# A change to a kernel

A Trainium2 kernel in raw Bass. Each change is traced through the code before it is run; then its result is given, and at the end why.

## The inputs

From the reference program:

~~~python
D_MODEL = 1024
BATCH = 1
SEQ = 256
DEPTH = 2
DEC_BATCH = 1
DEC_SEQ = 512
PAST_LEN = 128
F32 = jnp.float32
NORM_EPS = 1e-6
HEAD_DIM = 64
ROT_DIM = HEAD_DIM // 4
ROPE_THETA = 500000.0
A_PATTERNS = ((128, 1), (512, 4), (2048, 16))
A_GROUPS = len(A_PATTERNS)
A_HEADS = 6
A_WIDTH = A_HEADS * HEAD_DIM
A_QKV = A_GROUPS * A_WIDTH
B_HEADS = 4
B_HEAD_DIM = 128
B_WIDTH = B_HEADS * B_HEAD_DIM
B_CONV = 3
B_CHUNK = 64
C_HEADS = 4
C_QK_DIM = HEAD_DIM
C_V_DIM = 2 * C_QK_DIM
C_QK_WIDTH = C_HEADS * 2 * C_QK_DIM
C_WIDTH = C_HEADS * C_V_DIM
C_QBLK = 128
N_BRANCH = 3
BRANCH_WIDTH = A_WIDTH + B_WIDTH + C_WIDTH
D_FF = -(-8 * D_MODEL // (3 * 256)) * 256
IN_SPLITS = (A_QKV, A_QKV, A_QKV, B_WIDTH, B_WIDTH, B_WIDTH, 4 * B_HEADS,
             C_QK_WIDTH, C_QK_WIDTH, C_WIDTH, N_BRANCH * D_MODEL)
IN_COLS = sum(IN_SPLITS)
IN_OFFSETS = tuple(int(v) for v in np.cumsum(IN_SPLITS)[:-1])
kernel_name = "hybrid_dilated_mlstm_diffattn_encoder"
def setup_inputs(seed: int = 0) -> dict:
    key = jax.random.key(seed)
    ks = jax.random.split(key, 24)
    def nrm(k, shape, scale):
        return jax.random.normal(k, shape, F32) * scale
    def gain(k, shape):
        return 1.0 + 0.05 * jax.random.normal(k, shape, F32)
    forget_mask = jnp.array([0.0, 1.0, 0.0, 1.0], F32)[None, :, None]
    forget_init = jnp.linspace(3.0, 6.0, B_HEADS, dtype=F32)[None, None, :]
    return {
        "x_prompt": nrm(ks[0], (BATCH, SEQ, D_MODEL), 1.0),
        "x_sample": nrm(ks[1], (DEC_BATCH, DEC_SEQ, D_MODEL), 1.0),
        "norm1_g": gain(ks[2], (DEPTH, D_MODEL)),
        "w_in": nrm(ks[3], (DEPTH, D_MODEL, IN_COLS), D_MODEL ** -0.5),
        "a_qn_g": gain(ks[4], (DEPTH, HEAD_DIM)),
        "a_kn_g": gain(ks[5], (DEPTH, HEAD_DIM)),
        "b_conv_w": nrm(ks[6], (DEPTH, B_CONV, B_WIDTH), B_CONV ** -0.5),
        "b_conv_b": nrm(ks[7], (DEPTH, B_WIDTH), 0.02),
        "b_wq": nrm(ks[8], (DEPTH, B_HEADS, B_HEAD_DIM, B_HEAD_DIM), B_HEAD_DIM ** -0.5),
        "b_wk": nrm(ks[9], (DEPTH, B_HEADS, B_HEAD_DIM, B_HEAD_DIM), B_HEAD_DIM ** -0.5),
        "b_gate_bias": nrm(ks[10], (DEPTH, 4, B_HEADS), 0.1) + forget_mask * forget_init,
        "b_hn_g": gain(ks[11], (DEPTH, B_WIDTH)),
        "c_qn_g": gain(ks[12], (DEPTH, C_QK_DIM)),
        "c_kn_g": gain(ks[13], (DEPTH, C_QK_DIM)),
        "c_lambda": nrm(ks[14], (DEPTH, 4, C_QK_DIM), 0.1),
        "c_hn_g": gain(ks[15], (DEPTH, C_V_DIM)),
        "w_branch": nrm(ks[16], (DEPTH, BRANCH_WIDTH, D_MODEL), B_WIDTH ** -0.5),
        "w_out": nrm(ks[17], (DEPTH, D_MODEL, D_MODEL), D_MODEL ** -0.5),
        "norm2_g": gain(ks[18], (DEPTH, D_MODEL)),
        "w_ffn_in": nrm(ks[19], (DEPTH, D_MODEL, 2 * D_FF), D_MODEL ** -0.5),
        "w_ffn_out": nrm(ks[20], (DEPTH, D_FF, D_MODEL), D_FF ** -0.5),
    }
def setup_inputs(seed=0):
    import zlib
    import numpy as np
    out = dict(_drawn_inputs(seed))
    spreads = {}
    factors = {'a_qn_g': 8.0, 'a_kn_g': 8.0}
    for name, (base, spread) in spreads.items():
        noise = np.random.default_rng([zlib.crc32(name.encode()), seed]).standard_normal(out[name].shape)
        drawn = base * np.exp(spread * noise) if base else spread * noise
        out[name] = jnp.asarray(drawn.astype(out[name].dtype))
    for name, factor in factors.items():
        out[name] = (out[name] * factor).astype(out[name].dtype)
    return out
~~~

## The kernel

This version passes the check below. Parts that the changes do not touch are left out, as marked.

~~~python
from contextlib import ExitStack
import concourse.bass as bass
from concourse import mybir
import numpy as np
F32 = mybir.dt.float32
F32R = mybir.dt.float32r
ALU = mybir.AluOpType
ACT = mybir.ActivationFunctionType
AX_X = mybir.AxisListType.X
P = 128
D = 1024
KD = D // P
DEPTH = 2
SEQS = ((0, 2), (2, 4))
NT = 6
TOK = NT * P
HALF_TOK = TOK // 2
BANKS = 3
HALVES = tuple(slice(q * HALF_TOK, (q + 1) * HALF_TOK) for q in range(2))
EPS = 1e-6
HD = 64
ROT = 8
A_H = 6
A_G = 3
A_W = A_H * HD
A_DIL = (1, 4, 16)
B_H = 4
B_W = B_H * P
C_H = 4
C_W = C_H * P
D_FF = 2816
FF_TILES = D_FF // P
GROUPS = FF_TILES // 2
IN_COLS = 3 * A_G * A_W + 3 * B_W + 16 + 3 * C_W + 3 * D
COL_B = 3 * A_G * A_W
COL_BG = COL_B + 3 * B_W
COL_C = COL_BG + 16
COL_GATE = COL_C + 3 * C_W
MIX_ROWS = ((0, 3), (3, 4), (7, 4))
RAW = 3
SLOTS = 3
GSLOTS = 5
PSLOTS = 3
SUB = 1024
OUT_PART = A_W + 2 * A_H
# ... lines 46 to 66 left out
CHUNKS = chunk_list()
FIRST_SUB = [sum(len(s) for _, s in CHUNKS[:c]) for c in range(len(CHUNKS) + 1)]
C_BC, C_BG, C_BVO, C_C, C_BRANCH, C_OUT = 9, 10, 11, 15, 22, 26
C_GATE = (13, 14, 18, 19, 20, 21)
FFN_SUB0 = FIRST_SUB[-1]
WOUT = [(3, 0), (4, 0), (3, 1), (4, 1), (5, 0), (5, 1), (0, 0), (0, 1), (1, 0), (2, 0), (1, 1), (2, 1)]
FFN_TILES = (3, 4, 5, 0, 1, 2)
# ... lines 74 to 89 left out
GAP_A, GAP_B, GAP_C, ROUND = (1, 2, 4, 2.5), (4, 4, 6), 4, 0.45
# ... lines 91 to 120 left out
PREPS, UNITS, A_ORDER = prep_list()
LAST_USE = [1 + max(u for u, x in enumerate(UNITS) if p in x[3]) for p in range(len(PREPS))]
# ... lines 123 to 150 left out
def mask_of(g, s, t):
    if g == 0:
        return slice(0, 3, 2) if t == 0 else slice(1, 4, 2) if t == SEQS[s][1] - 1 else slice(1, 3)
    m = {(1, 1): 4, (1, 0): 5, (2, 1): 6, (2, 0): 7}[g, s]
    return slice(m, m + 1)
B_UNITS = [(s, h) for s in range(2) for h in range(B_H)]
# ... lines 157 to 172 left out
C_HEADS = [(s, h) for s in (1, 0) for h in range(C_H)]
C_UNITS = [(H, t) for H, (s, h) in enumerate(C_HEADS) for t in range(SEQS[s][1])]
C_LAST = [max(u for u, x in enumerate(C_UNITS) if x[0] == H) for H in range(len(C_HEADS))]
def c_folds(H):
    return [("c_fold", H, i) for i in ((0, 1) if SEQS[C_HEADS[H][0]][1] == 4 else (2,))]
C_FOLDS = [f for H in range(len(C_HEADS)) for f in c_folds(H)]
# ... lines 179 to 198 left out
def side_order():
    order = list(A_ORDER) + [(("a_merge", 0), 5)]
    for t in range(NT):
        order += [(("a_merge", t + 1), 0)] if t + 1 < NT else []
        order.append((("turn", 0, t), 6))
    order += b_order() + [(("turn_load", 1, 0), 0), (("turn_load", 1, 1), 0)] + c_order()
    order.insert(3, (("c_lambda",), 0))
    return order
def dense_cost(s):
    if s[0] == "piece":
        return 3.9 if s[1] < 9 else 5.2
    if s[0] == "turn":
        return 0.8
    if s[0] == "turn_load":
        return 0
    if s[0] == "branch":
        return 0.5 * MIX_ROWS[s[1]][1]
    return 3.9
def side_needs(s):
    kind = s[0]
    if kind == "a_load":
        return ("piece", 3 * PREPS[s[1]][0] + 3, 1) if PREPS[s[1]][0] < 2 else ("bc", 1, 1)
    if kind == "b_rows":
        return ("bg", 1)
    if kind == "c_fold":
        return ("piece", C_C + 2, NT - 1)
    if kind == "c_norm" and s[1] >= 4:
        return ("c_flip", s[1] - 4)
    return None
def dense_of(steps):
    return [s for s in steps if s[0] in ("piece", "bc", "bg", "gate", "branch", "turn", "wout")]
def tile_of(m):
    return m if m < NT else FFN_TILES[m - NT]
# ... lines 232 to 289 left out
STEPS = schedule()
DENSE = dense_of(STEPS)
INDEX = {s: n for n, s in enumerate(DENSE)}
DONE_AT = [1 + max(n for s, n in INDEX.items() if chunk_of(s)[0] == c) for c in range(len(CHUNKS))]
STAGED = [s for s in DENSE if s[0] in ("piece", "bc", "bg", "gate")]
STAGE = {s: m for m, s in enumerate(STAGED)}
FLIP_BANK = [s for s in STEPS if s[0] in ("c_fold", "c_flip")]
MIXES = {s: i for i, s in enumerate([s for s in DENSE if s[0] == "branch"])}
MIX_LAST = len(MIXES) - 2 * KD
MIX_LIST = list(MIXES)
HEADS = {s: i for i, s in enumerate([s for s in STAGED if s[0] == "piece" and (
    s[1] % 3 < 2 if s[1] < 9 else s[1] in (C_C, C_C + 1))])}
PLAIN = {s: i for i, s in enumerate([s for s in STAGED if s not in HEADS])}
def split_plan():
    plan = {}
    for c in range(2, len(CHUNKS)):
        before = [s for s in DENSE[DONE_AT[c - 2]:] if chunk_of(s)[0] == c - 1]
        before = [s for s in before if INDEX[s] < min(n for x, n in INDEX.items() if chunk_of(x)[0] == c)]
        subs = list(range(FIRST_SUB[c], FIRST_SUB[c + 1]))
        for j, n in enumerate(subs):
            plan.setdefault(before[j * len(before) // len(subs)], []).append((c, n))
    return plan
SPLITS = split_plan()
class Tally:
    def __init__(self, eng, sem):
        self.eng, self.sem, self.n, self.base = eng, sem, 0, 0
    def __call__(self, ins):
        ins.then_inc(self.sem, 1)
        self.n += 1
    def wait(self):
        self.eng.wait_ge(self.sem, self.base + self.n)
    def link(self, ins):
        self(ins)
        self.wait()
def build(nc, io):
    ctx = ExitStack()
    with ctx:
        def sb(name, shape, dt=F32):
            return ctx.enter_context(nc.sbuf_tensor(name, shape, dt))
        def sem(name):
            s = ctx.enter_context(nc.semaphore(name))
            sems.append(s)
            return s
        sems = []
        def dram(name, shape):
            return nc.dram_tensor(name, shape, F32, kind="Internal").ap()
# ... lines 336 to 342 left out
        nmx_d = dram("nmx_d", (2, B_H, TOK))
        gate_t = dram("gate_t", (3, D, TOK))
        mix_t = dram("mix_t", (D, TOK))
        x_save = dram("x_save", (TOK, D))
        xh, xl = sb("xh", [P, KD, TOK], F32R), sb("xl", [P, KD, TOK], F32R)
        wh, wl = sb("wh", [P, 2, 4, SUB], F32R), sb("wl", [P, 2, 4, SUB], F32R)
        oh, ol = sb("oh", [P, 4, TOK], F32R), sb("ol", [P, 4, TOK], F32R)
        wraw = sb("wraw", [P, RAW, SUB])
        ident = sb("ident", [P, P])
        masks = sb("masks", [P, 8, P])
        rope = sb("rope", [P, 4, 16])
        wide = sb("wide", [P, D])
        stage = sb("stage", [P, SLOTS, 512])
        eps = sb("eps", [P, 1])
        a_gain = sb("a_gain", [P, 2, HD])
# ... lines 358 to 372 left out
        ps = ctx.enter_context(nc.psum_tensor("ps", [P, 8, 512], F32))
        used = {}
        def area(phase, n):
            at = used.get(phase, 0)
            used[phase] = at + n
            assert at + n <= arena_floats, (phase, at + n)
            return arena[:, at:at + n]
# ... lines 380 to 421 left out
        stage_rows = stage[:, :, :].rearrange("p r n -> p (r n)")
        gated = [stage_rows[:, i * HALF_TOK:(i + 1) * HALF_TOK] for i in range(GSLOTS - 1)] + [area("c", HALF_TOK)]
        part_mix = [c_in_at[:, 0:HALF_TOK], c_in_at[:, 512:512 + HALF_TOK], area("c", HALF_TOK)]
        turn_in = wide[:, :].rearrange("p (r n) -> p r n", r=2)
# ... lines 426 to 429 left out
        gain2_in = sem("gain2_in")
        w_in_s = [sem(f"w_loaded{r}") for r in range(RAW)]
        w_hi = sem("w_hi")
        w_lo = sem("w_lo")
        d_done = sem("d_done")
        act_staged = sem("act_staged")
        mixed = sem("mixed")
        stored = [sem(f"stored{i}") for i in range(SLOTS)]
        mix_stored = [sem(f"mix_stored{i}") for i in range(GSLOTS)]
        gate_in = [sem(f"gate_in{i}") for i in range(GSLOTS)]
        part_in = [sem(f"part_in{i}") for i in range(PSLOTS)]
        act_c, dve_c = sem("act_chain"), sem("dve_chain")
# ... lines 442 to 458 left out
        b_cin, b_win, b_vin = sem("b_cin"), sem("b_win"), sem("b_vin")
        b_conv, b_exp, b_u_s, b_qk, b_qke, b_dg, b_dec, b_sc, b_wt, b_nd, b_h, b_sq, b_ssq, b_rs, b_fin = (
            sem("b_" + x) for x in ("conv", "exp", "u", "qk", "qke", "dg", "dec", "sc", "wt", "nd", "h", "sq",
                                    "ssq", "rs", "fin"))
# ... lines 463 to 472 left out
        c_fl, c_fhi, c_flo = sem("c_fl"), sem("c_fhi"), sem("c_flo")
        r_hi, r_lo = sem("r_hi"), sem("r_lo")
        x_new = sem("x_new")
        f_in, f_ex, f_hf, f_hi, f_lo, f_out, f_add, f_ch = (
            sem("f_" + x) for x in ("in", "ex", "hf", "hi", "lo", "out", "add", "ch"))
        A_STORES, cnt = [], [0, 0]
        for u, (g, s, t, _) in enumerate(UNITS):
# ... lines 480 to 488 left out
        FREED = []
        for n, s in enumerate(DENSE):
# ... lines 491 to 495 left out
            elif kind == "branch":
                FREED.append((mixed, MIXES[s] + 1))
            elif kind == "turn":
                FREED.append((t_lo, NT * s[1] + s[2] + 1))
            else:
                FREED.append((x_new, WOUT.index(s[1:]) + 1))
        def decay(n, d, j):
            if d == 0:
                at = sum(n - i for i in range(j)) * P
                dm = b_d[:, 0, at:at + (n - j) * P]
                return dm, dm[:, 0:P]
            at = sum(i + 1 for i in range(j)) * P
            dm = b_d[:, 1, at:at + (j + 1) * P]
            return dm, dm[:, j * P:(j + 1) * P]
        def score_bank(nk, h):
            per = 4 // nk
            at = 512 * (nk * (h % 2) + h // 2 // per) + P * nk * (h // 2 % per)
            return side[:, at:at + nk * P]
        def turned(nk):
            return 0 if nk == 2 else 1024
        def unit_out(u):
            return 1536 if len(UNITS[u][3]) == 2 else 1024
        AT_TURN, AT_OUT, AT_FOLD = 1024, 1536, 2048
        def flip_bank_free(eng, step):
            before = [s[0] for s in FLIP_BANK[:FLIP_BANK.index(step)]]
            if "c_fold" in before:
                eng.wait_ge(c_qkt, before.count("c_fold"))
            if "c_flip" in before:
                eng.wait_ge(c_flo, before.count("c_flip"))
        def mix_rows(hi, d):
            return (xh if hi else xl)[:, d, :] if d < 4 else (oh if hi else ol)[:, d - 4, :]
        def ps_bank(n):
            return ps[:, n % BANKS, :]
        start = ctx.enter_context(nc.semaphore("start"))
        with nc.Block() as block:
            @block.sync
            def _(sp):
                sp.dma_start(ident[:, :], io["t_ident"]).then_inc(start, 16)
                sp.dma_start(masks[:, :, :], io["t_masks"]).then_inc(start, 16)
                sp.dma_start(rope[:, :, :], io["t_rope"]).then_inc(start, 16)
                xp = io["x_prompt"].rearrange("b (t p) d -> p (b t) d", p=P)
                xs = io["x_sample"].rearrange("b (t p) d -> p (b t) d", p=P)
                sp.dma_start(x[:, 0:2, :], xp).then_inc(start, 16)
                sp.dma_start(x[:, 2:NT, :], xs).then_inc(start, 16)
                sp.wait_ge(start, 80)
            @block.vector
            def _(dve):
                dve.memset(eps[:, :], EPS)
        with nc.Fori(0, DEPTH) as layer:
            with nc.Block() as block:
# ... lines 546 to 552 left out
                def in_sub(a):
                    return FFN_SUB0 + 10 + 6 * (a - 2)
                def out_sub(a):
                    return FFN_SUB0 + 14 + 6 * (a - 1)
                def ffn(step_in, step_out, eng, tallies=()):
                    step_in(0, 0, FFN_SUB0, 0, "first")
                    step_in(0, 1, FFN_SUB0 + 4, 1, "second")
                    step_out(0, 0, FFN_SUB0 + 8, 0, "body")
# ... lines 561 to 572 left out
                    step_in(0, GROUPS - 1, in_sub(GROUPS - 1), 0, "body")
                    step_out(0, GROUPS - 2, out_sub(GROUPS - 2), 1, "before last")
                    step_out(0, GROUPS - 1, out_sub(GROUPS - 2) + 2, 0, "last")
                @block.sync
                def _(sp):
                    bc = lambda ap: ap.partition_broadcast(P)
                    sp.dma_start(wide[:, :], bc(io["norm1_g"][layer])).then_inc(gain1_in, 16)
                    sp.dma_start(a_gain[:, 0, :], bc(io["a_qn_g"][layer])).then_inc(a_gain_in, 16)
                    sp.dma_start(a_gain[:, 1, :], bc(io["a_kn_g"][layer])).then_inc(a_gain_in, 16)
                    def small_loads():
                        sp.dma_start(c_gain[:, 0, :], bc(io["c_qn_g"][layer])).then_inc(const_in, 16)
                        sp.dma_start(c_gain[:, 1, :], bc(io["c_kn_g"][layer])).then_inc(const_in, 16)
                        sp.dma_start(c_hgain[:, :], bc(io["c_hn_g"][layer])).then_inc(const_in, 16)
                        sp.dma_start(gate_bias[0:4, :], io["b_gate_bias"][layer].rearrange("k h -> h k"),
                                     allow_slow_non_contiguous=True
                                     ).then_inc(const_in, 16)
                        for j in range(3):
                            sp.dma_start(conv_w[:, j, :], io["b_conv_w"][layer, j].rearrange("(h c) -> c h", c=P),
                                         allow_slow_non_contiguous=True
                                         ).then_inc(const_in, 16)
                        sp.dma_start(conv_b[:, :], io["b_conv_b"][layer].rearrange("(h c) -> c h", c=P),
                                     allow_slow_non_contiguous=True
                                     ).then_inc(const_in, 16)
                        sp.dma_start(lam_c[:, :], io["t_lam"][layer]).then_inc(const_in, 16)
                    for c, (kind, subs) in enumerate(CHUNKS):
                        if c == 2:
                            small_loads()
                        if c == 3:
                            sp.dma_start(x_save.rearrange("(t p) d -> p t d", p=P), x).then_inc(x_saved, 16)
                        for j, (src, k0, nk, col, w) in enumerate(subs):
                            n = FIRST_SUB[c] + j
                            if n >= RAW:
                                sp.wait_ge(w_lo, n - RAW + 1)
                            sp.dma_start(wraw[:, n % RAW, 0:nk * w].rearrange("p (k n) -> p k n", k=nk),
                                         w_of[src][layer, :, k0:k0 + nk, col:col + w]
                                         ).then_inc(w_in_s[n % RAW], 16)
                    def sp_in(i, a0, base, par, kind):
                        for j in range(4):
                            r = (base + j) % RAW
                            sp.wait_ge(w_lo, 12 * i + (base + j - RAW + 1))
                            sp.dma_start(wraw[:, r, :].rearrange("p (k n) -> p k n", k=KD),
                                         w_gu[layer, j % 2, 2 * (2 * i + a0) + j // 2]).then_inc(w_in_s[r], 16)
                    def sp_out(i, a0, base, par, kind):
                        for j in range(2):
                            r = (base + j) % RAW
                            sp.wait_ge(w_lo, 12 * i + (base + j - RAW + 1))
                            sp.dma_start(wraw[:, r, :], w_dn[layer, 2 * (2 * i + a0) + j]).then_inc(w_in_s[r], 16)
                    ffn(sp_in, sp_out, sp)
                    sp.wait_ge(x_saved, 16)
                @block.gpsimd
                def _(pool):
                    def wait_stage(m):
                        for i in range(SLOTS):
                            cnt = (m + SLOTS - i) // SLOTS
                            if cnt:
                                pool.wait_ge(stored[i], 16 * cnt)
                    def store_staged(step):
                        m = STAGE[step]
                        slot = stage[:, m % SLOTS, :]
                        if step in HEADS:
                            pool.wait_ge(h_ready, HEADS[step] + 1)
                        else:
                            pool.wait_ge(act_staged, PLAIN[step] + 1)
                        if step[0] == "bg":
                            dst, src = gates_b[:, HALVES[step[1]]], slot[0:16, 0:HALF_TOK]
                        elif step[0] == "gate":
                            _, b, d, q = step
                            dst, src = gate_t[b, d * P:(d + 1) * P, HALVES[q]], slot[:, 0:HALF_TOK]
                        elif step[0] == "bc":
                            _, h, q = step
                            dst, src = conv_in[h * P:(h + 1) * P, HALVES[q]], slot[:, 0:HALF_TOK]
                        else:
                            c, t = step[1:]
                            rows = slice(t * P, (t + 1) * P)
                            if c < 9:
                                dst, src = qkv_a[rows, c % 3, c // 3, :], slot[:, 0:A_W]
                            elif c < C_C:
                                dst = b_vo[rows, c - C_BVO].rearrange("p h e -> p (h e)")
                                src = slot[:, 0:B_W]
                            else:
                                dst, src = qkv_c[rows, c - C_C, :], slot[:, 0:C_W]
                        pool.dma_start(dst, src).then_inc(stored[m % SLOTS], 16)
                        if m == len(STAGED) - 1:
                            wait_stage(m)
                            for i in range(GSLOTS - 2):
                                load_gate(i)
                    parts = []
                    def first_parts(ready):
                        while len(parts) < PSLOTS - 1 and 2 * len(parts) + 1 <= ready:
                            load_part(len(parts))
                            parts.append(ready)
                    def wait_mix_stored(i):
                        pool.wait_ge(mix_stored[i % GSLOTS], 16 * (i // GSLOTS + 1))
                    def load_gate(i):
                        _, b, d, q = MIX_LIST[i]
                        if i - GSLOTS >= MIX_LAST:
                            pool.wait_ge(r_lo, i - GSLOTS - MIX_LAST + 1)
                        elif i >= GSLOTS:
                            wait_mix_stored(i - GSLOTS)
                        elif i == GSLOTS - 1:
                            pool.wait_ge(b_dec, len(B_UNITS))
                        pool.dma_start(gated[i % GSLOTS], gate_t[b, d * P:(d + 1) * P, HALVES[q]]
                                       ).then_inc(gate_in[i % GSLOTS], 16)
                    def load_part(j):
                        _, b, d, q = MIX_LIST[MIX_LAST + j]
                        if j < 2:
                            pool.wait_ge(c_tr, len(C_FOLDS))
                        if j >= PSLOTS:
                            pool.wait_ge(mixed, MIX_LAST + j - PSLOTS + 1)
                        wait_mix_stored(MIXES["branch", 1, d, q])
                        pool.dma_start(part_mix[j % PSLOTS], mix_t[d * P:(d + 1) * P, HALVES[q]]
                                       ).then_inc(part_in[j % PSLOTS], 16)
                    def mix(step):
                        _, b, d, q = step
                        i = MIXES[step]
                        if i == MIX_LAST:
                            first_parts(2 * KD)
                            pool.wait_ge(d_done, INDEX["turn", 1, NT - 1] + 1)
                            pool.dma_start(wide[:, :], io["norm2_g"][layer].partition_broadcast(P)
                                           ).then_inc(gain2_in, 16)
                        if b < 2:
                            pool.wait_ge(mixed, i + 1)
                            if b:
                                wait_mix_stored(MIXES["branch", 0, d, q])
                            add = {"accum_op": ALU.add} if b else {}
                            pool.dma_start(mix_t[d * P:(d + 1) * P, HALVES[q]], gated[i % GSLOTS], **add
                                           ).then_inc(mix_stored[i % GSLOTS], 16)
                        if i + GSLOTS - 2 < len(MIXES):
                            load_gate(i + GSLOTS - 2)
                        if b == 1:
                            first_parts(i - 2 * KD - 3)
                        if b < 2:
                            return
                        j = i - MIX_LAST
                        if j + PSLOTS - 1 < 2 * KD:
                            load_part(j + PSLOTS - 1)
                        if KD <= j < KD + NT:
                            t = FFN_TILES[j - KD]
                            if j == KD:
                                pool.wait_ge(c_flo, len(C_HEADS))
                            pool.dma_start(x[:, t, :], x_save[t * P:(t + 1) * P, :]).then_inc(x_back, 16)
                    loads = [0, 0, 0]
                    def load_prep(p):
                        g, s, tq, tk = PREPS[p]
                        r = p % 3
                        if p == 0:
                            pool.wait_ge(n_xn, NT)
                            pool.wait_ge(x_saved, 16)
                            pool.wait_ge(n_lo, NT)
                        if p >= 3:
                            pool.wait_ge(a_tr, p - 2)
                            pool.wait_ge(a_pv, LAST_USE[p - 3])
                        if p % len(PREPS) == 0 or PREPS[p - 1][0] != g:
# ... lines 726 to 746 left out
                    def store_unit(u):
                        g, s, t, _ = UNITS[u]
                        pool.wait_ge(a_ov, u + 1)
                        for p0, m, row, step in token_rows(g, s, t, False):
                            pool.dma_start(parts_a[row:row + step * (m - 1) + 1:step, g, :], a_o[p0:p0 + m, u % 2, :]
                                           ).then_inc(a_stored[u % 2], 16)
                    def load_merge(t):
                        if t == 0:
                            for i in range(2):
                                pool.wait_ge(a_stored[i], 16 * A_STORES[-1][i])
                        if t >= 2:
                            pool.wait_ge(m_out, t - 1)
                        pool.dma_start(m_in[:, t % 2, :, :], parts_a[t * P:(t + 1) * P, :, :]
                                       ).then_inc(m_loaded[t % 2], 16)
                    def load_conv(u):
                        s, h = B_UNITS[u]
                        t0, n = SEQS[s]
                        if u:
                            pool.wait_ge(b_conv, u)
                        pool.dma_start(b_c[:, 1:1 + n * P], conv_in[h * P:(h + 1) * P, t0 * P:(t0 + n) * P]
                                       ).then_inc(b_cin, 16)
                    def load_decay(u):
                        s, h = B_UNITS[u]
                        t0, n = SEQS[s]
                        if u >= 2:
                            pool.wait_ge(b_dec, u - 1)
                        pool.dma_start(b_nb[:, u % 2, :, 0:n * P], nmx_d[:, h, t0 * P:(t0 + n) * P].partition_broadcast(P)
                                       ).then_inc(b_nbin[u % 2], 16)
                    def load_vo(u):
                        s, h = B_UNITS[u]
                        t0, n = SEQS[s]
                        rows = slice(t0 * P, (t0 + n) * P)
                        pool.dma_start(b_v[:, 0:n, 0:P], b_vo[rows, 0, h, :].rearrange("(t p) e -> p t e", p=P)
                                       ).then_inc(b_vin, 16)
                        pool.dma_start(b_og[:, 0:n, :], b_vo[rows, 1, h, :].rearrange("(t p) e -> p t e", p=P)
                                       ).then_inc(b_vin, 16)
                    def load_c(H):
                        s, h = C_HEADS[H]
                        t0, n = SEQS[s]
                        rows = slice(t0 * P, (t0 + n) * P)
                        if H == 0:
                            pool.wait_ge(b_dec, len(B_UNITS))
                            wait_stage(STAGE["piece", C_C + 2, NT - 1])
                        else:
                            pool.wait_ge(c_tr, C_FOLDS.index(c_folds(H - 1)[-1]) + 1)
                        for i in range(2):
                            pool.dma_start(c_in[:, i, 0:n, :], qkv_c[rows, i, h * P:(h + 1) * P].rearrange(
                                "(t p) e -> p t e", p=P)).then_inc(c_lin, 16)
                    def load_cv(H):
                        s, h = C_HEADS[H]
                        t0, n = SEQS[s]
                        rows = slice(t0 * P, (t0 + n) * P)
                        if H == 0:
                            pool.wait_ge(b_qk, len(B_UNITS))
                        if H >= 2:
                            pool.wait_ge(c_pv, C_LAST[H - 2] + 1)
                        pool.dma_start(c_v[:, H % 2, 0:n, :], qkv_c[rows, 2, h * P:(h + 1) * P].rearrange(
                            "(t p) e -> p t e", p=P)).then_inc(c_vin[H % 2], 16)
                    def load_turn(b, t):
                        if b == 1 and t == 0:
                            pool.wait_ge(b_store, 16 * len(B_UNITS))
                        if t >= 2:
                            pool.wait_ge(d_done, INDEX["turn", b, t - 2] + 1)
                        pool.dma_start(turn_in[:, t % 2, :], o_tok[t * P:(t + 1) * P, :]).then_inc(t_in[t % 2], 16)
                    for step in STEPS:
                        kind = step[0]
                        if step in STAGE:
                            store_staged(step)
                        elif step in MIXES:
                            mix(step)
                        if kind == "a_load":
# ... lines 818 to 866 left out
                        elif kind == "c_fold":
                            H = step[1]
                            if step[2] and H + 1 < len(C_HEADS):
                                load_c(H + 1)
                        elif kind == "c_out":
                            if step[1] in C_LAST and C_LAST.index(step[1]) + 2 < len(C_HEADS):
                                load_cv(C_LAST.index(step[1]) + 2)
                        elif kind == "turn_load":
                            load_turn(*step[1:])
                    for sem_, total in [(a_loaded[i], loads[i]) for i in range(3)] + [
# ... lines 877 to 879 left out
                            (gain2_in, 1), (x_back, NT)] + [
                            (s_, (len(MIXES) - i + GSLOTS - 1) // GSLOTS) for i, s_ in enumerate(gate_in)] + [
                            (s_, (2 * KD - i + PSLOTS - 1) // PSLOTS) for i, s_ in enumerate(part_in)]:
                        pool.wait_ge(sem_, 16 * total)
                @block.scalar
                def _(act):
                    chain = Tally(act, act_c)
                    nc.scalar.preload_act_table_set("natural_log_exp_and_others")
                    def split(c, n):
                        half, j = c % 2, n - FIRST_SUB[c]
                        w = CHUNKS[c][1][j][2] * CHUNKS[c][1][j][4]
                        act.wait_ge(w_in_s[n % RAW], 16 * (n // RAW + 1))
                        if c >= 2:
                            act.wait_ge(d_done, DONE_AT[c - 2])
                        act.activation(wh[:, half, j, 0:w], wraw[:, n % RAW, 0:w], ACT.Copy).then_inc(w_hi, 1)
                    def rstd(out, ss, n):
                        chain.link(act.activation(out, ss, ACT.Ln, scale=1.0 / n, bias=eps[:, 0:1]))
                        return act.activation(out, out, ACT.Exp, scale=-0.5)
                    def sigmoid(x, src):
                        chain.link(act.activation(x, src, ACT.Exp, scale=-1.0))
                        chain.link(act.activation(x, x, ACT.Ln, bias=1.0))
                        return act.activation(x, x, ACT.Exp, scale=-1.0)
                    def rms(m):
                        t = tile_of(m)
                        if m >= NT:
                            act.wait_ge(x_new, WOUT.index((t, 1)) + 1)
                        if m >= 2:
                            act.wait_ge(n_xn, m - 1)
                        s = norm_s[:, m % 2, :]
                        chain.link(act.activation(x_sq, x[:, t, :], ACT.Square, accum_out=s[:, 0:1]))
                        rstd(s[:, 1:2], s[:, 0:1], D).then_inc(n_rstd, 1)
                    def norm(m):
                        t = tile_of(m)
                        act.wait_ge(n_tr, m + 1)
                        act.activation(xh[:, :, t * P:(t + 1) * P],
                                       side[:, 1024 * (m % 2):1024 * (m % 2) + 1024].rearrange("p (k n) -> p k n", k=KD),
                                       ACT.Copy).then_inc(n_hi, 1)
                    def stage_slot(step):
                        m = STAGE[step]
                        if m >= SLOTS:
                            act.wait_ge(stored[m % SLOTS], 16 * (m // SLOTS))
                        return stage[:, m % SLOTS, :]
                    def dense(step):
                        n = INDEX[step]
# ... lines 924 to 948 left out
                        elif kind == "branch" and step[1] == 2:
                            i = MIXES[step]
                            act.wait_ge(mixed, i + 1)
                            act.activation(mix_rows(True, step[2])[:, HALVES[step[3]]], gated[i % GSLOTS], ACT.Copy
                                           ).then_inc(r_hi, 1)
                        elif kind == "turn":
# ... lines 955 to 960 left out
                    def side_step(step):
# ... lines 962 to 1017 left out
                        elif kind == "b_decay":
# ... lines 1019 to 1022 left out
                            for d in range(2):
                                for j in range(n):
# ... lines 1025 to 1030 left out
                                    if d == 1 and j > 0:
                                        ins = act.activation(dm[:, 0:j * P], bank[:, 0:j * P], ACT.Exp, bias=g)
                            ins.then_inc(b_dec, 1)
                        elif kind == "b_out":
                            u = step[1]
# ... lines 1036 to 1044 left out
                        elif kind == "c_fold":
                            _, H, part = step
                            n = SEQS[C_HEADS[H][0]][1]
                            if H == 0:
                                act.wait_ge(b_sc, len(B_UNITS))
                            act.wait_ge(c_tr, C_FOLDS.index(step) + 1)
                            if part != 1:
                                ins = act.activation(c_qt[:, H % 2, 0:n * P], side[:, AT_FOLD:AT_FOLD + n * P], ACT.Copy,
# ... lines 1053 to 1078 left out
                        elif kind == "c_norm":
                            H = step[1]
# ... lines 1081 to 1086 left out
                        elif kind == "c_flip":
                            H = step[1]
# ... lines 1089 to 1097 left out
                    def f_split(i, base, half, j):
                        act.wait_ge(w_in_s[base % RAW], 64 * i + 16 * (base // RAW + 1))
                        act.activation(wh[:, half, j, :], wraw[:, base % RAW, :], ACT.Copy).then_inc(w_hi, 1)
                    for step in STEPS:
                        if step[0] == "rms":
# ... lines 1103 to 1114 left out
                    def silu(i, a0, par, ft):
                        act.wait_ge(f_in, 4 * i + (2 * a0 + ft + 1))
                        act.activation(f_e[:, ft, :].rearrange("p (h n) -> p h n", h=2),
                                       ps[:, 4 * ft:4 * ft + 2, 0:HALF_TOK], ACT.Tanh, scale=0.5).then_inc(f_ex, 1)
                        act.wait_ge(f_hf, 4 * i + (2 * a0 + ft + 1))
                        act.activation(oh[:, 2 * par + ft, :], f_h[:, ft, :], ACT.Copy, scale=0.5).then_inc(f_hi, 1)
# ... lines 1121 to 1133 left out
                    def act_out(i, a0, base, par, kind):
                        if kind == "last":
                            return
                        act.wait_ge(f_in, 4 * i + min(2 * (a0 + 2), 2 * GROUPS))
                        for j in range(4 if kind == "body" else 2):
                            f_split(i, base + 2 + j, 0, j)
                    ffn(act_in, act_out, act)
                @block.vector
                def _(dve):
                    chain = Tally(dve, dve_c)
                    fch = Tally(dve, f_ch)
                    def split(c, n):
                        half, j = c % 2, n - FIRST_SUB[c]
                        w = CHUNKS[c][1][j][2] * CHUNKS[c][1][j][4]
                        dve.wait_ge(w_hi, n + 1)
                        dve.tensor_tensor(wl[:, half, j, 0:w], wraw[:, n % RAW, 0:w],
                                          wh[:, half, j, 0:w].bitcast(F32), ALU.subtract).then_inc(w_lo, 1)
                    def rms(m):
                        t = tile_of(m)
                        dve.wait_ge(n_rstd, m + 1)
                        if m == 0 or m == NT:
                            dve.wait_ge(gain1_in if m == 0 else gain2_in, 16)
                        if m >= 2:
                            dve.wait_ge(n_tr, m - 1)
                        dve.scalar_tensor_tensor(xn[:, m % 2, :], x[:, t, :], norm_s[:, m % 2, 1:2], wide[:, :],
                                                 ALU.mult, ALU.mult).then_inc(n_xn, 1)
                    def norm(m):
                        t = tile_of(m)
                        dve.wait_ge(n_hi, m + 1)
                        blk = side[:, 1024 * (m % 2):1024 * (m % 2) + 1024].rearrange("p (k n) -> p k n", k=KD)
                        dve.tensor_tensor(xl[:, :, t * P:(t + 1) * P], blk, xh[:, :, t * P:(t + 1) * P].bitcast(F32),
                                          ALU.subtract).then_inc(n_lo, 1)
# ... lines 1166 to 1193 left out
                    def rest_of_mix(j):
                        _, b, d, q = MIX_LIST[MIX_LAST + j]
                        dve.wait_ge(r_hi, j + 1)
                        dve.tensor_tensor(mix_rows(False, d)[:, HALVES[q]], gated[(MIX_LAST + j) % GSLOTS],
                                          mix_rows(True, d)[:, HALVES[q]].bitcast(F32), ALU.subtract).then_inc(r_lo, 1)
                    def dense(step):
                        n = INDEX[step]
# ... lines 1201 to 1203 left out
                        elif kind == "branch":
                            i = MIXES[step]
                            e = gated[i % GSLOTS]
                            dve.wait_ge(gate_in[i % GSLOTS], 16 * (i // GSLOTS + 1))
                            dve.wait_ge(d_done, n + 1)
                            ins = dve.tensor_tensor(e, ps_bank(n)[:, 0:HALF_TOK], e, ALU.mult)
# ... lines 1210 to 1236 left out
                    def side_step(step):
# ... lines 1238 to 1299 left out
                        elif kind == "b_gates":
# ... lines 1301 to 1308 left out
                            dve.scalar_tensor_tensor(g_f[0:4, :, :], g_lf[0:4, :, :], -1.0, g_lf[0:4, :, :], ALU.mult,
                                                     ALU.max).then_inc(bg_abs, 1)
                            chain.link(dve.tensor_scalar(g_lf[0:4, :, :], g_lf[0:4, :, :], 0.0, None, ALU.min))
                        elif kind == "b_scan":
# ... lines 1313 to 1318 left out
                            def in_order(ap):
                                v = ap[0:4, d, sl]
                                return v if d == 0 else v[:, ::-1]
# ... lines 1322 to 1327 left out
                        elif kind == "b_conv":
# ... lines 1329 to 1331 left out
                            S = n * P
# ... lines 1333 to 1348 left out
                        elif kind == "b_silu":
                            u = step[1]
                            S = SEQS[B_UNITS[u][0]][1] * P
# ... lines 1352 to 1367 left out
                        elif kind == "b_score":
# ... lines 1369 to 1371 left out
                            dve.wait_ge(b_sc, u + 1)
                            dve.wait_ge(b_dec, u + 1)
                            for j in range(n):
                                f, b = decay(n, 0, j)[0], decay(n, 1, j)[0]
# ... lines 1376 to 1378 left out
                        elif kind == "b_out":
# ... lines 1380 to 1382 left out
                            S = n * P
# ... lines 1384 to 1425 left out
                        elif kind == "c_score":
# ... lines 1427 to 1429 left out
                            dve.tensor_reduce(c_s[:, u % 4, 0:2], side[:, 0:1024].rearrange("p (m n) -> p m n", m=2)[:, :, 0:n * P],
                                              AX_X, ALU.max, negate=True).then_inc(c_mx, 1)
                        elif kind == "c_mix":
                            u = step[1]
# ... lines 1434 to 1442 left out
                        elif kind == "c_norm":
                            H = step[1]
# ... lines 1445 to 1460 left out
                        elif kind == "c_flip":
                            H = step[1]
# ... lines 1463 to 1470 left out
                    def f_split(i, base, half, j):
                        dve.wait_ge(w_hi, 12 * i + (base + 1))
                        dve.tensor_tensor(wl[:, half, j, :], wraw[:, base % RAW, :], wh[:, half, j, :].bitcast(F32),
                                          ALU.subtract).then_inc(w_lo, 1)
# ... lines 1475 to 1487 left out
                    def silu(i, a0, par, ft):
                        e = f_e[:, ft, :]
                        e2 = e.rearrange("p (h n) -> p h n", h=2)
                        dve.wait_ge(f_ex, 4 * i + (2 * a0 + ft + 1))
                        fch.link(dve.scalar_tensor_tensor(e2, e2, 1.0, ps[:, 4 * ft:4 * ft + 2, 0:HALF_TOK], ALU.add,
                                                          ALU.mult))
                        dve.tensor_tensor(f_h[:, ft, :].rearrange("p (h n) -> p h n", h=2),
                                          ps[:, 4 * ft + 2:4 * ft + 4, 0:HALF_TOK], e2, ALU.mult).then_inc(f_hf, 1)
                        dve.wait_ge(f_hi, 4 * i + (2 * a0 + ft + 1))
                        dve.scalar_tensor_tensor(ol[:, 2 * par + ft, :], f_h[:, ft, :], 0.5,
                                                 oh[:, 2 * par + ft, :].bitcast(F32), ALU.mult, ALU.subtract
                                                 ).then_inc(f_lo, 1)
                    def dve_in(i, a0, base, par, kind):
                        if kind == "first":
                            for ft in range(2):
                                silu(i, a0, par, ft)
                                for j in range(2 * ft, 2 * ft + 2):
                                    f_split(i, base + 4 + j, 0, j)
                            return
                        for j in range(2):
                            f_split(i, base + 4 + j, 1, j)
                        for ft in range(2):
                            silu(i, a0, par, ft)
                    def dve_out(i, a0, base, par, kind):
                        splits = {"body": 4, "before last": 2, "last": 0}[kind]
                        for q in range(12):
                            t, h = q // 2, q % 2
                            xx = x[:, t, h * 512:(h + 1) * 512]
                            dve.wait_ge(f_out, 24 * i + (12 * a0 + q + 1))
                            dve.tensor_tensor(xx, ps[:, q % 8, :], xx, ALU.add).then_inc(f_add, 1)
                            if q % 2 == 1 and q // 2 < splits:
                                f_split(i, base + 2 + q // 2, 0, q // 2)
# ... lines 1520 to 1523 left out
                def _(pe):
                    def product(out, ah, al, bh, bl, first, last):
                        pe.matmul(out, ah, bh, start=first, stop=False)
                        pe.matmul(out, ah, bl, start=False, stop=False)
                        return pe.matmul(out, al, bh, start=False, stop=last)
                    def wait_bank(n):
                        if n >= BANKS:
                            sem_, val = FREED[n - BANKS]
                            pe.wait_ge(sem_, val)
                    def weights(c, j, k, w):
                        sl = slice(k * w, (k + 1) * w)
                        return wh[:, c % 2, j, sl], wl[:, c % 2, j, sl]
                    def dense(step):
# ... lines 1537 to 1540 left out
                        if kind == "piece" or kind == "wout":
                            if kind == "piece":
                                c, t = step[1:]
                            else:
                                t, c = step[1], C_OUT + step[2]
                                pe.wait_ge(r_lo, KD if t >= NT // 2 else 2 * KD)
                            w = CHUNKS[c][1][0][4]
                            if c == 0:
# ... lines 1549 to 1580 left out
                    def half_product(bank, half, j, nk, w_row, at, cols, tok, sh, sl):
                        for k in range(nk):
                            sl_ = slice(k * w_row + at, k * w_row + at + cols)
                            mm = product(bank[0:cols, 0:HALF_TOK], wh[:, half, j, sl_], wl[:, half, j, sl_],
                                         sh[:, k, tok], sl[:, k, tok], k == 0, k == nk - 1)
                        return mm
                    def wide_product(pair, half, j, nk, w_row, at, cols, sh, sl):
                        for k in range(nk):
                            sl_ = slice(k * w_row + at, k * w_row + at + cols)
                            for w, acts in ((wh, (sh, sl)), (wl, (sh,))):
                                for a, v in enumerate(acts):
                                    for q in range(2):
                                        mm = pe.matmul(pair[0:cols, q, 0:HALF_TOK], w[:, half, j, sl_],
                                                       v[:, k, q * HALF_TOK:(q + 1) * HALF_TOK],
                                                       start=(k == 0 and w is wh and a == 0),
                                                       stop=(k == nk - 1 and w is wl))
                        return mm
                    def norm(m):
                        pe.wait_ge(n_xn, m + 1)
                        if m >= 2:
                            pe.wait_ge(n_lo, m - 1)
                        for k in range(KD):
                            at = 1024 * (m % 2) + k * P
                            mm = pe.transpose(side[:, at:at + P], xn[:, m % 2, k * P:(k + 1) * P], ident[:, :])
                        mm.then_inc(n_tr, 1)
                    def side_step(step):
# ... lines 1607 to 1722 left out
                        elif kind == "c_score":
                            u = step[1]
                            H, t = C_UNITS[u]
                            n = SEQS[C_HEADS[H][0]][1]
                            pe.wait_ge(c_qkt, C_FOLDS.index(c_folds(H)[-1]) + 1)
                            if u == 0:
                                pe.wait_ge(b_h, len(B_UNITS))
# ... lines 1730 to 1758 left out
                        elif kind == "c_flip":
                            H = step[1]
# ... lines 1761 to 1814 left out
            def _(sp):
                sp.dma_start(io["y_prompt"].rearrange("b (t p) d -> p (b t) d", p=P), x[:, 0:2, :]).then_inc(start, 16)
                sp.dma_start(io["y_sample"].rearrange("b (t p) d -> p (b t) d", p=P), x[:, 2:NT, :]
                             ).then_inc(start, 16)
                sp.wait_ge(start, 112)
_INS = ["x_prompt", "x_sample", "norm1_g", "w_in", "a_qn_g", "a_kn_g", "b_conv_w", "b_conv_b", "b_wq", "b_wk",
        "b_gate_bias", "b_hn_g", "c_qn_g", "c_kn_g", "c_lambda", "c_hn_g", "w_branch", "w_out", "norm2_g", "w_ffn_in",
        "w_ffn_out"]
_OUTS = [("y_prompt", (1, 256, D)), ("y_sample", (1, 512, D))]
def kernel(**inputs):
# ... lines 1825 to 1832 left out
    for name, a in given.items():
        arrays[f"in_{name}"] = a
        io[name] = nc.dram_tensor(f"in_{name}", a.shape, _mybir.dt.from_np(a.dtype), kind="ExternalInput").ap()
    for name, shape in _OUTS:
        io[name] = nc.dram_tensor(f"out_{name}", shape, F32, kind="ExternalOutput").ap()
# ... lines 1838 to 1841 left out
~~~

## The check

Each version is built for the chip and then run in the instruction-level simulator with its race detector on. The run must end, and the outputs must be finite and agree with the reference within bounds. A version can fail by a data race, a semaphore race, a deadlock, NaN or inf, wrong values, a read of memory that it has not written, or a refusal by the build. The simulator fills memory that was never written with NaN and refuses most reads of bytes that still belong to an earlier tile.

## Change 1, to the kernel above

~~~diff
--- before.py
+++ after.py
@@ -594,9 +594,28 @@
                                      allow_slow_non_contiguous=True
                                      ).then_inc(const_in, 16)
                         sp.dma_start(lam_c[:, :], io["t_lam"][layer]).then_inc(const_in, 16)
+                    def load_gates(first, end):
+                        for i in range(first, end):
+                            _, b, d, q = MIX_LIST[i]
+                            if i == 0:
+                                for r in range(SLOTS):
+                                    sp.wait_ge(stored[r], 16 * ((len(STAGED) - 1 + SLOTS - r) // SLOTS))
+                            if i - GSLOTS >= MIX_LAST:
+                                sp.wait_ge(r_lo, i - GSLOTS - MIX_LAST + 1)
+                            elif i >= GSLOTS:
+                                sp.wait_ge(mix_stored[i % GSLOTS], 16 * (i // GSLOTS))
+                            elif i == GSLOTS - 1:
+                                sp.wait_ge(b_dec, len(B_UNITS))
+                            sp.dma_start(gated[i % GSLOTS], gate_t[b, d * P:(d + 1) * P, HALVES[q]]
+                                         ).then_inc(gate_in[i % GSLOTS], 16)
+                    first_gate = 0
                     for c, (kind, subs) in enumerate(CHUNKS):
                         if c == 2:
                             small_loads()
+                        if c > C_BRANCH + 2:
+                            last_gate = {1: 10, 2: 18, 3: 34}[c - C_BRANCH - 2]
+                            load_gates(first_gate, last_gate)
+                            first_gate = last_gate
                         if c == 3:
                             sp.dma_start(x_save.rearrange("(t p) d -> p t d", p=P), x).then_inc(x_saved, 16)
                         for j, (src, k0, nk, col, w) in enumerate(subs):
@@ -606,6 +625,7 @@
                             sp.dma_start(wraw[:, n % RAW, 0:nk * w].rearrange("p (k n) -> p k n", k=nk),
                                          w_of[src][layer, :, k0:k0 + nk, col:col + w]
                                          ).then_inc(w_in_s[n % RAW], 16)
+                    load_gates(first_gate, len(MIXES))
                     def sp_in(i, a0, base, par, kind):
                         for j in range(4):
                             r = (base + j) % RAW
@@ -652,10 +672,6 @@
                             else:
                                 dst, src = qkv_c[rows, c - C_C, :], slot[:, 0:C_W]
                         pool.dma_start(dst, src).then_inc(stored[m % SLOTS], 16)
-                        if m == len(STAGED) - 1:
-                            wait_stage(m)
-                            for i in range(GSLOTS - 2):
-                                load_gate(i)
                     parts = []
                     def first_parts(ready):
                         while len(parts) < PSLOTS - 1 and 2 * len(parts) + 1 <= ready:
@@ -663,16 +679,6 @@
                             parts.append(ready)
                     def wait_mix_stored(i):
                         pool.wait_ge(mix_stored[i % GSLOTS], 16 * (i // GSLOTS + 1))
-                    def load_gate(i):
-                        _, b, d, q = MIX_LIST[i]
-                        if i - GSLOTS >= MIX_LAST:
-                            pool.wait_ge(r_lo, i - GSLOTS - MIX_LAST + 1)
-                        elif i >= GSLOTS:
-                            wait_mix_stored(i - GSLOTS)
-                        elif i == GSLOTS - 1:
-                            pool.wait_ge(b_dec, len(B_UNITS))
-                        pool.dma_start(gated[i % GSLOTS], gate_t[b, d * P:(d + 1) * P, HALVES[q]]
-                                       ).then_inc(gate_in[i % GSLOTS], 16)
                     def load_part(j):
                         _, b, d, q = MIX_LIST[MIX_LAST + j]
                         if j < 2:
@@ -697,8 +703,6 @@
                             add = {"accum_op": ALU.add} if b else {}
                             pool.dma_start(mix_t[d * P:(d + 1) * P, HALVES[q]], gated[i % GSLOTS], **add
                                            ).then_inc(mix_stored[i % GSLOTS], 16)
-                        if i + GSLOTS - 2 < len(MIXES):
-                            load_gate(i + GSLOTS - 2)
                         if b == 1:
                             first_parts(i - 2 * KD - 3)
                         if b < 2:
~~~

### Trace

1. The hunks in order.
- Sync queue, before the chunk loop: a new `load_gates(first, end)` issues the DMA into `gated[i % GSLOTS]` from `gate_t`, increments `gate_in[i % GSLOTS]`, and waits on `stored`, `r_lo`, `mix_stored` or `b_dec`. `first_gate = 0` is added.
- Inside the chunk loop: for `c > C_BRANCH + 2`, gates up to 10, 18 or 34 are issued before the weights of chunk c.
- After the chunk loop: `load_gates(first_gate, len(MIXES))`.
- Gpsimd queue: the priming loads after the last staged store go, with `wait_stage(m)`.
- Gpsimd: `load_gate` goes.
- Gpsimd: `load_gate(i + GSLOTS - 2)` inside `mix` goes.

2. Which numbers apply? `MIX_ROWS` has three branches, and a branch has KD = 8 values of d and two halves, so there are 48 mixes. This agrees with `MIX_LAST = len(MIXES) - 2 * KD` = 32 as the start of the last branch. With C_BRANCH = 22, the condition first holds at c = 25. `C_OUT` is 26 and the output projection uses `C_OUT + step[2]` with step[2] in 0 and 1, so the last chunk is 27. The keys 1, 2 and 3 cover c = 25, 26 and 27, so there is no key error. The sync order is gates 0..9, chunk 25, gates 10..17, chunk 26, gates 18..33, chunk 27, gates 34..47.

3. Do the moved waits keep the same slot counts? Old gate i waited for `wait_mix_stored(i - 5)`, that is 16 * ((i-5)//5 + 1) = 16 * (i//5). The new line waits for `16 * (i // GSLOTS)` on the same semaphore. For i = 5 it is 16 on slot 0; for i = 33 it is 96 on slot 3, the sixth store, by mix 28. For i = 37 the wait is r_lo >= 1, for i = 47 it is r_lo >= 11. The counts match.

4. Are the first reads of `gate_t` ordered after its stores? At i = 0 sync waits for `16 * ((len(STAGED) - 1 + SLOTS - r) // SLOTS)` on each of the three slots. That equals `wait_stage(len(STAGED) - 1)`, whose count is (m + 3 - i)//3 with m = len(STAGED) - 1. The full increment of each store means its data has landed, as the Trainium skill's page "DMA: Bandwidth & Descriptors" states. Gates 1 to 47 follow on the same issuing queue, behind that wait.

5. Gate 3 is now issued before mix 0 instead of after it. Does it overwrite a live stage slot? `stage_rows` holds 3 * 512 = 1536 floats, and slots 0..3 take 4 * 384 = 1536. All staged stores have read their source by the wait of step 4. Gate 4 uses `area("c", HALF_TOK)`, and its `b_dec` wait for 8 units came along. No data hazard arises here. Operands are DRAM to SBUF, F32 to F32, legal on the sync queue.

6. The removed `wait_stage(m)` also ordered later gpsimd work. `load_c(0)` has its own `wait_stage(STAGE["piece", C_C + 2, NT - 1])`. `load_part` waits for `c_tr`, `mixed` for reused slots, and the mix store. `load_part(0)` and `load_part(1)` write through `c_in_at`, guarded by `c_tr`. These do not lean on the removed wait.

7. Can the new interleaving stall the weights? A weight sub waits for `sp.wait_ge(w_lo, n - RAW + 1)` with RAW = 3. Chunk 27 is one half of the output projection: 8 k-rows times 512 columns is 4096 floats per partition. A sub is at most SUB = 1024 floats and `wh` has four sub places per half, so the chunk has exactly 4 subs. Let F = FIRST_SUB[27]. The subs wait for w_lo >= F-2, F-1, F and F+1. The last one therefore needs the split of sub F itself.

8. When is sub F split? `split_plan` for c = 27 takes `DENSE[DONE_AT[25]:]` with chunk 26 and an index below the first chunk-27 step. Chunk 26 holds the steps `("wout", t, 0)`; `WOUT` starts (3,0), (4,0), (3,1). So `before` can hold only (3,0) and (4,0), and sub F is attached to (3,0), j = 0. `chunk_of` is left out, but the PE line `t, c = step[1], C_OUT + step[2]` fixes that chunk. On ACT and DVE this split comes at that step of the common `STEPS` order.

9. Where does (3,0) stand against the mixes? PE runs `pe.wait_ge(r_lo, KD if t >= NT // 2 else 2 * KD)`, which for t = 3 is r_lo >= 8. r_lo rises once per `rest_of_mix(j)`, after `r_hi >= j + 1`, and r_hi comes from the `branch` step with b = 2. Eight increments need mixes 32..39. PE has to produce these products itself, so in an order that can run they stand before (3,0) in `DENSE`. This holds whatever the left-out `schedule` does elsewhere.

10. Can mixes 34..39 complete before sub F is split? DVE at mix 34 waits for `gate_in[4]` at 16 * (34//5 + 1) = 112, the seventh load into slot 4. Those loads are gates 4, 9, 14, 19, 24, 29 and 34. Gate 34 is issued only by the final `load_gates(34, 48)`, after all four subs of chunk 27. DVE stops in mix 34 at the latest. ACT also stops at `act.wait_ge(mixed, i + 1)`, needing mixed >= 35.

11. The chain closes: gate 34 stands behind sub F+3 on sync. Sub F+3 waits for w_lo >= F+1. That needs ACT and DVE to reach the step (3,0). Both stand at mix 34, which waits for gate 34. Could another increment fill w_lo? Only `split` and `f_split` raise it, each once per sub in order, and FFN splits come later in the same programs. Could ACT have split sub F early? Its program order puts mix 34 first.

12. Was this cycle present before? Gpsimd issued gate 34 in mix(31), since 31 + 5 - 2 = 34, independently of the sync queue. Sync could stand at sub F+3 while gates continued, so the move created the cycle.

13. Do earlier chunks stall too? Chunk 25's last sub needs its own first split, attached to a chunk-24 step, while gates 10 and above are behind it. The assignment of branch steps to chunks 22..25 is in left-out `chunk_list` and `chunk_of`, so an earlier stop is possible but is not decided here. It would be of the same kind.

14. Weighing: the data orderings of steps 3 to 5 hold, and no build refusal shows. The cycle of steps 7 to 11 stands on every schedule, in layer 0 at the latest at mix 34. Nothing times it away, since each wait is on an instruction queued behind another blocked wait. The forecast is that the simulator stops with sync, DVE, ACT and, through `wait_bank`, PE all waiting.

Verdict before the run: it deadlocks (chance of passing: 4 in 100).

### Result

The version deadlocked.

~~~text
DeadlockException: Deadlock detected!
simulate(): machine quiescent with 16 timeline(s) still parked — deadlock:
  Core 0: DVE waits for SP, SP waits for DVE.
  The program has branches, so an instruction said to be still to come may never run.
  Core 0: DVE is stuck at I-6025 (EventSemaphore, just before kernel.py:1213): gate_in0 (Sem120) is 0 and must be >= 16. SP I-701 (DMACopy, kernel.py:609) would add 16, but comes 7 instructions after I-14662, where SP is stuck; 9 more instructions would add to it.
  Core 0: SP is stuck at I-14662 (FusedRegOps, just before kernel.py:625): w_lo (Sem108) is 87 and must be >= 88. DVE I-4091 (TensorTensor, kernel.py:1153) adds 1 on each pass of its loop, and DVE is stuck in that loop at
~~~

## Trying a fix

DVE waits for the first load into slot 0, `gate_in0` >= 16. SP stands 7 instructions before that DMA at `w_lo` >= 88 (87 reached); from `n - RAW + 1` this is the load of sub 90, which needs sub 87 split. The cut message names no further cause. `if c > C_BRANCH + 2` puts gate 0 behind all of chunk 24, while ACT and DVE split sub 87 at a dense step, likely after mix 0. Step 13 left this open; steps 7 to 11 give the same slip at chunk 27. A repair that keeps the gate loads on SP must issue, before each weight load, every gate whose mix stands no later than the split that this load awaits. `SPLITS` and `INDEX` give that order for all chunks; other fixed counts would guess it. The loads stay on SP.

~~~diff
--- before.py
+++ after.py
@@ -610,15 +610,15 @@
                                          ).then_inc(gate_in[i % GSLOTS], 16)
                     first_gate = 0
+                    split_at = {m: INDEX[s] for s, todo in SPLITS.items() for _, m in todo}
                     for c, (kind, subs) in enumerate(CHUNKS):
                         if c == 2:
                             small_loads()
-                        if c > C_BRANCH + 2:
-                            last_gate = {1: 10, 2: 18, 3: 34}[c - C_BRANCH - 2]
-                            load_gates(first_gate, last_gate)
-                            first_gate = last_gate
                         if c == 3:
                             sp.dma_start(x_save.rearrange("(t p) d -> p t d", p=P), x).then_inc(x_saved, 16)
                         for j, (src, k0, nk, col, w) in enumerate(subs):
                             n = FIRST_SUB[c] + j
+                            last_gate = len([s for s in MIX_LIST if INDEX[s] <= split_at.get(n - RAW, -1)])
+                            load_gates(first_gate, last_gate)
+                            first_gate = last_gate
                             if n >= RAW:
                                 sp.wait_ge(w_lo, n - RAW + 1)
~~~

Each weight load now follows every gate needed up to the split it awaits. A gate waits only for earlier mixes, whose weights are queued before it, so both kinds of cycle close. `MIX_LIST` follows `DENSE`, and the splits come in rising order, so each of the 48 gates is issued once. The risk is a left-out split placement, or an arena ordering that the gpsimd queue used to give and the moved waits lack. A pass is likely. Chance of passing: 80 in 100.

The patched version passed the check.

The pass confirms that the new order closes the cycle; the patched version was not run on a chip. The patch cures the fault and keeps the gate loads on SP. Like change 1, it does without the fixed lead of gpsimd, where mix i issued gate i + 3: a gate past the awaited split can stand behind a weight load. "A gate waits only for earlier mixes" is false for gate 0 (`stored`) and gate 4 (`b_dec`).

## Why change 1 failed

The rule comes from code and message: a wait is never met if an increment that it still needs stands, on an in-order queue, behind an instruction that cannot proceed until that wait is met. Before the change, gpsimd's priming loads and `load_gate(i + GSLOTS - 2)` stood outside the weight queue and protected these lines. A chip would hang too: the Trainium skill's page "Debugging Trainium Hangs" lists unsatisfiable semaphore waits as a cause.

The trace in hindsight. The forecast was right, and the kind of cycle too, but the trace followed a later instance, in steps 7 to 11. By the printed code that cycle also stands, though no run shows it. The reported stop comes earlier, at gate 0, before chunk 25.

Step 13 left the earlier stop open because `chunk_list` and `chunk_of` are left out, and looked only at gates 10 and above behind chunk 25. The result settles that doubt: gate 0, behind the chunks before 25, blocks first. The pass of the patched version agrees with this kind of cycle, but does not test the two places apart.

To carry over. When loads move onto an in-order queue that already waits on a consumer's progress, check for each such wait that every moved load the consumer needs before that progress is issued ahead of it. Check also that no wait moved with a load needs a later load of the same queue. Begin with the very first moved load.
